# A change to a kernel

A Trainium2 kernel in Tile for eight cores. Each change is traced through the code before it is run; then its result is given, and at the end why.

## The inputs

From the reference program:

~~~python
D_MODEL = 1024
BATCH = 1
SEQ = 512
DEPTH = 2
CONV_CH = D_MODEL // 4
CONV_WIDTH = 31
MOBA_HEADS = 4
MOBA_HEAD_DIM = D_MODEL // 16
MOBA_WIDTH = MOBA_HEADS * MOBA_HEAD_DIM
MOBA_BLOCK = 256
MOBA_TOPK = 3
MOBA_Q_CHUNK = 64
GLA_HEADS = 4
GLA_WIDTH = D_MODEL // 2
GLA_DV = GLA_WIDTH // GLA_HEADS
GLA_DK = GLA_DV // 2
GLA_GATE_RANK = 16
GLA_TAU = 16.0
GLA_CHUNK = 32
MIX_WIDTH = CONV_CH + MOBA_WIDTH + GLA_WIDTH
D_FF = 2816
FFN_CONV_WIDTH = 3
NORM_EPS = 1e-6
NEG_INF = -1e30
COL_A = 2 * CONV_CH
COL_B = 3 * MOBA_WIDTH
COL_C_Q = GLA_HEADS * GLA_DK
COL_C_K = GLA_HEADS * GLA_DK
COL_C_V = GLA_WIDTH
COL_C_G = GLA_GATE_RANK
COL_C_R = GLA_WIDTH
COL_C = COL_C_Q + COL_C_K + COL_C_V + COL_C_G + COL_C_R
IN_COLS = COL_A + COL_B + COL_C
kernel_name = "hybrid_conformer_moba_gla_convffn"
_drawn_inputs = setup_float32
def setup_float32(seed: int = 0) -> dict:
    key = jax.random.key(0)
    ks = jax.random.split(key, 20)
    f32 = jnp.float32
    n = lambda k, shape, s: jax.random.normal(k, shape, f32) * s
    return {
        "x": n(ks[0], (BATCH, SEQ, D_MODEL), 1.0),
        "norm_mix_g": 1.0 + n(ks[1], (DEPTH, D_MODEL), 0.05),
        "w_in": n(ks[2], (DEPTH, D_MODEL, IN_COLS), D_MODEL ** -0.5),
        "conv_w": n(ks[3], (DEPTH, CONV_WIDTH, CONV_CH), CONV_WIDTH ** -0.5),
        "conv_b": n(ks[4], (DEPTH, CONV_CH), 0.02),
        "conv_ln_g": 1.0 + n(ks[5], (DEPTH, CONV_CH), 0.05),
        "conv_ln_b": n(ks[6], (DEPTH, CONV_CH), 0.02),
        "moba_out_g": 1.0 + n(ks[7], (DEPTH, MOBA_WIDTH), 0.05),
        "gla_gate_w": n(ks[8], (DEPTH, GLA_GATE_RANK, GLA_HEADS * GLA_DK), GLA_GATE_RANK ** -0.5),
        "gla_gate_b": n(ks[9], (DEPTH, GLA_HEADS * GLA_DK), 0.1),
        "gla_out_g": 1.0 + n(ks[10], (DEPTH, GLA_WIDTH), 0.05),
        "w_out": n(ks[11], (DEPTH, MIX_WIDTH, D_MODEL), MIX_WIDTH ** -0.5),
        "norm_ffn_g": 1.0 + n(ks[12], (DEPTH, D_MODEL), 0.05),
        "ffn_w_up": n(ks[13], (DEPTH, D_MODEL, 2 * D_FF), D_MODEL ** -0.5),
        "ffn_conv_w": n(ks[14], (DEPTH, FFN_CONV_WIDTH, 2 * D_FF), FFN_CONV_WIDTH ** -0.5),
        "ffn_conv_b": n(ks[15], (DEPTH, 2 * D_FF), 0.02),
        "ffn_w_down": n(ks[16], (DEPTH, D_FF, D_MODEL), D_FF ** -0.5),
        "final_g": 1.0 + n(ks[17], (D_MODEL,), 0.05),
    }
def setup_float32(seed=0):
    import zlib
    import numpy as np
    out = dict(_drawn_inputs(seed))
    spreads = {}
    factors = {'conv_b': 3.122, 'conv_ln_b': 5.706, 'ffn_conv_b': 2.952}
    for name, (base, spread) in spreads.items():
        noise = np.random.default_rng([zlib.crc32(name.encode()), seed]).standard_normal(out[name].shape)
        drawn = base * np.exp(spread * noise) if base else spread * noise
        out[name] = __import__('jax').numpy.asarray(drawn.astype(out[name].dtype))
    for name, factor in factors.items():
        out[name] = (out[name] * factor).astype(out[name].dtype)
    return out
def setup_inputs():
    return {k: jnp.asarray(v).astype(jnp.bfloat16) for k, v in setup_float32(0).items()}
~~~

## The kernel

This version passes the check below. Parts that the changes do not touch are left out, as marked.

~~~python
import ml_dtypes
import numpy as np
import concourse.bass as bass
from concourse import mybir
ALL = ("core_a", "core_b", "hbm")
PAIR = ("core_a", "core_b")
T = 256
EPS = 1e-6
LEAD = 1e4
def input_shard_spec():
    return {
        "norm_ffn_g": (None, ALL),
        "final_g": (ALL,),
        "conv_w": (None, None, ALL),
        "conv_b": (None, ALL),
        "conv_ln_g": (None, ALL),
        "conv_ln_b": (None, ALL),
        "gla_gate_w": (None, None, PAIR),
        "gla_gate_b": (None, PAIR),
        "w_out": (None, None, ALL),
        "ffn_w_down": (None, None, ALL),
    }
def _tables():
    p = np.arange(128)
    ident = np.eye(128)
    ones = np.ones((128, 128))
    cmask = np.where(p[None, :] <= p[:, None], 0.0, -1e30)
    gmask = ((p[:, None] // 32 == p[None, :] // 32) & (p[:, None] <= p[None, :])).astype(float)
    kmask = (p[:, None] // 32 == np.arange(4)[None, :]).astype(float)
    rep = (p[:, None] % 32 == np.arange(32)[None, :]).astype(float)
    return np.concatenate([ident, ones, cmask, gmask, kmask, rep], axis=1).astype(ml_dtypes.bfloat16)
def _ftables():
    t = np.arange(T)
    sm = np.broadcast_to((t % 32 != 0).astype(float), (128, T))
    es = np.where(np.arange(128) < 64, -1.0 / 16, 1.0 / 16)[:, None]
    mh = np.full((128, 4), -0.5)
    km = (np.arange(128)[:, None] // 32 == np.arange(4)[None, :]).astype(float)
    return np.concatenate([sm, es, mh, km], axis=1).astype(np.float32)
class VAP:
    def __init__(self, root, chain, rep):
        self.root, self.chain, self.rep = root, chain, rep
    def __getitem__(self, key):
        return VAP(self.root, self.chain + [("__getitem__", (key,), {})], self.rep[key])
    def _do(self, name, a, k):
        return VAP(self.root, self.chain + [(name, a, k)], getattr(self.rep, name)(*a, **k))
    def rearrange(self, *a, **k):
        return self._do("rearrange", a, k)
    def unsqueeze(self, *a):
        return self._do("unsqueeze", a, {})
    def to_broadcast(self, *a):
        return self._do("to_broadcast", a, {})
    def real(self):
        ap = self.root.view(self.root.bank)
        for name, a, k in self.chain:
            ap = getattr(ap, name)(*a, **k)
        return ap
class VT:
    def __init__(self, banks, shape, dtype, bf):
        self.banks, self.shape, self.dtype, self.bf = banks, shape, dtype, bf
        self.bank = None
        self.todo = 0
        self.ops = []
    def view(self, b):
        n = 1
        for s in self.shape[1:]:
            n *= s
        t = self.banks[b][:]
        if self.dtype == self.bf:
            t = t.bitcast(self.bf)
        t = t[0 : self.shape[0], 0:n]
        if len(self.shape) == 3:
            t = t.rearrange("p (a b) -> p a b", a=self.shape[1])
        return t
    def __getitem__(self, key):
        return VAP(self, [], self.view(0))[key]
class Op:
    def __init__(self, idx):
        self.idx = idx
        self.alts = []
        self.reads, self.writes = [], []
        self.preds, self.succs = set(), []
        self.vts = []
        self.table = None
        self.dma = 0.0
        self.lat = 0.0
        self.after = 0.0
        self.eng = None
        self.issued = 0.0
        self.prio = 0.0
        self.boost = 0.0
        self.lead = 0.0
        self.done = None
def _fsize(ap):
    n = 1
    for s in ap.shape[1:]:
        n *= s
    return n
class Rec:
    ENG = ("PE", "DVE", "ACT", "Pool", "SP")
    def __init__(self, nc, engines, mybir):
        self.nc, self.engines = nc, engines
        self.ops = []
        self.lead = 0.0
        self.acc = {}
        self.grp = None
        self.alt = None
        self.bf = mybir.dt.bfloat16
        self.f32 = mybir.dt.float32
        A = mybir.ActivationFunctionType
        self.tables = {A.Softplus: "sp", A.Exp: "et", A.Tanh: "et"}
    def rep(self, ap):
        return ap.rep if isinstance(ap, VAP) else ap
    def box(self, ap):
        r = self.rep(ap)
        key = ("v", id(ap.root)) if isinstance(ap, VAP) else r.tensor.name
        es = 4 if "32" in str(r.dtype) else 2
        (ps, pc), *rest = [list(x) for x in r.ap]
        p0, off = divmod(r.offset, ps)
        starts = [off]
        run = 1
        for s, c in sorted(([s, c] for s, c in rest if s), key=lambda v: v[0]):
            if s == run and len(starts) == 1:
                run *= c
            else:
                starts = [o + s * i for o in starts for i in range(c)]
        m = 0
        for o in starts:
            a, z = o * es // 4, -(-(o + run) * es // 4)
            m |= ((1 << (z - a)) - 1) << a
        return key, (p0, p0 + pc, m)
    def is_ap(self, x):
        return isinstance(x, VAP) or hasattr(x, "tensor")
    def cost(self, eng, m, a, k):
        out = k.get("out", a[0] if a else None)
        aps = [x for x in list(a) + list(k.values()) if self.is_ap(x)]
        n = _fsize(self.rep(out))
        psum = any(isinstance(x, VAP) for x in aps)
        wide = [self.rep(x) for x in aps if _fsize(self.rep(x)) > 4]
        n = max(_fsize(self.rep(x)) for x in aps)
        allbf = all(x.dtype == self.bf for x in wide)
        cols = sum(1 for q in ("scale", "bias", "scalar", "scalar1", "scalar2") if self.is_ap(k.get(q)))
        if eng == "PE":
            rhs = a[2] if m == "matmul" else a[1]
            return max(27.0, 0.513 * (_fsize(self.rep(rhs)) if m == "matmul" else 128))
        if eng == "ACT":
            return (51 if isinstance(k["in_"], VAP) else 94) + 0.833 * n + 93 * (cols + ("accum_out" in k))
        if eng == "DVE":
            if m == "memset":
                return 15 + 0.3 * n
            base = 65.0 + 61 * cols + (65 if "accum_out" in k else 0)
            if m in ("tensor_copy", "tensor_scalar"):
                return base + ((0.52 if allbf else 1.04) if psum else (0.27 if allbf else 0.53)) * n
            if m == "tensor_tensor":
                return base + (0.53 if allbf and not psum else 1.04) * n
            if m == "tensor_tensor_scan":
                return base + 2.02 * n
            return base + 1.04 * n
        if eng == "Pool":
            if m == "memset":
                return 30.0
            if n <= 4:
                return 346 + 159 * n
            return 60 + 2.21 * n + 170 * cols
        return 50.0
    def call(self, eng, m, a, k):
        if self.alt is not None:
            self.alt.append((eng, m, a, k))
            return
        if self.grp is not None:
            self.grp.append((eng, m, a, k))
            return
        return self.add([(eng, [(m, a, k)])])
    def add(self, alts, reads=None, writes=None):
        op = Op(len(self.ops))
        op.lead = self.lead
        for eng, calls in alts:
            op.alts.append((eng, calls, sum(self.cost(eng, m, a, k) for m, a, k in calls)))
        for m, a, k in [x for _, calls in alts for x in calls]:
            if m == "ag":
                op.writes.append(a[0])
                op.reads.append(a[1])
                continue
            for i, x in enumerate(a):
                if self.is_ap(x):
                    (op.writes if i == 0 else op.reads).append(x)
            for n, x in k.items():
                if self.is_ap(x):
                    (op.writes if n in ("out", "accum_out") else op.reads).append(x)
            if alts[0][0] == "ACT" and m == "activation" and k["func"] in self.tables:
                op.table = self.tables[k["func"]]
        for lst, wr in ((op.reads, False), (op.writes, True)):
            for ap in lst:
                r = self.rep(ap)
                if "DRAM" in str(r.space) and not isinstance(ap, VAP):
                    continue
                key, b = self.box(ap)
                hist = self.acc.setdefault(key, [])
                keep = []
                for o, w, hb in hist:
                    ov = b[0] < hb[1] and hb[0] < b[1] and (b[2] & hb[2]) != 0
                    if ov and (w or wr) and o is not op:
                        op.preds.add(o)
                    covered = wr and o is not op and b[0] <= hb[0] and hb[1] <= b[1] and (hb[2] & ~b[2]) == 0
                    if not covered:
                        keep.append((o, w, hb))
                keep.append((op, wr, b))
                self.acc[key] = keep
                if isinstance(ap, VAP) and ap.root not in op.vts:
                    op.vts.append(ap.root)
        for v in op.vts:
            v.ops.append(op)
        self.ops.append(op)
        return op
    def pre(self, dst, done):
        op = Op(len(self.ops))
        op.done = done
        key, b = self.box(dst)
        self.acc.setdefault(key, []).append((op, True, b))
        op.alts = [("SP", [], 0.0)]
        self.ops.append(op)
    def group(self):
        return _Group(self)
    def flex(self, *fns):
        self.alt = []
        for f in fns:
            f()
        alts, self.alt = self.alt, None
        return self.add([(e, [(m, a, k)]) for e, m, a, k in alts])
    def vt(self, shape, dtype):
        return VT(self.banks, shape, dtype, self.bf)
    LAT = {"PE": 197.0, "DVE": 140.0, "ACT": 160.0, "Pool": 80.0, "SP": 60.0}
    KEEP = 0.6
    BIAS = {"DVE": 200.0, "ACT": 0.0, "Pool": 0.0}
    SELF = {"PE": 0.0, "DVE": 127.0, "ACT": 140.0, "Pool": 100.0, "SP": 0.0}
    def schedule(self):
        ops = self.ops
        for o in ops:
            for p in o.preds:
                p.succs.append(o)
            for v in o.vts:
                v.todo += 1
        for o in reversed(ops):
            d = min(x[2] for x in o.alts)
            best = o.lead
            for s in o.succs:
                best = max(best, s.prio)
            o.prio = d + o.lat + o.dma + 100.0 + best
        npred = {o: len(o.preds) for o in ops}
        fin, feng = {}, {}
        free = dict(self.free)
        cur_table = None
        dma_free = self.dma_free
        hw = []
        bank_free = [0.0] * 8
        bank_eng = [None] * 8
        bank_used = [False] * 8
        ready = {e: [] for e in self.ENG}
        rdy = {}
        def push(o):
            for e, _, _ in o.alts:
                ready[e].append(o)
        def data_ready(o, e):
            t = o.after
            for p in o.preds:
                if p.eng == e == "Pool" and o.dma:
                    t = max(t, p.issued)
                elif p.lat or p.dma:
                    t = max(t, fin[p])
                else:
                    t = max(t, fin[p] + (self.SELF[e] if feng[p] == e else self.LAT[feng[p]]))
            return t
        def bank_for(e, n):
            c = sorted((bank_free[b] + (self.SELF[e] if bank_eng[b] == e else self.LAT.get(bank_eng[b], 0.0)), b) for b in range(7) if not bank_used[b])
            return c[:n] if len(c) >= n else None
        left = len(ops)
        seq = []
        for o in ops:
            if o.done is not None:
                fin[o], feng[o] = o.done, "SP"
                o.lat = 1.0
                left -= 1
                for s in o.succs:
                    npred[s] -= 1
        for o in ops:
            if not npred[o] and o.done is None:
                push(o)
        while left:
            best = None
            for e in self.ENG:
                cand = []
                for o in ready[e]:
                    t = max(free[e], data_ready(o, e))
                    need = [v for v in o.vts if v.bank is None]
                    if need:
                        bk = bank_for(e, len(need))
                        if bk is None:
                            continue
                        t = max(t, bk[-1][0])
                    dur = next(d for x, _, d in o.alts if x == e)
                    if e == "ACT" and o.table and o.table != cur_table:
                        t = max(t, free[e] + 1290.0)
                    if e == "SP":
                        if len(hw) >= 8:
                            t = max(t, hw[-8])
                    cand.append((t, dur, o))
                if not cand:
                    continue
                tmin = min(c[0] for c in cand)
                t, dur, o = max((c for c in cand if c[0] <= tmin + 40.0), key=lambda c: (c[2].prio + c[2].boost, -c[2].idx))
                if len(o.alts) > 1:
                    end = t + dur + self.BIAS[e]
                    other = min(max(free[x], data_ready(o, x)) + d + self.BIAS[x] for x, _, d in o.alts if x != e)
                    if other < end:
                        rest = [c for c in cand if c[2] is not o]
                        if not rest:
                            best = min(best, (t + 1e-3, e, o, dur), key=lambda b: b[0]) if best else (t + 1e-3, e, o, dur)
                            continue
                        tmin = min(c[0] for c in rest)
                        t, dur, o = max((c for c in rest if c[0] <= tmin + 40.0), key=lambda c: (c[2].prio + c[2].boost, -c[2].idx))
                if best is None or t < best[0]:
                    best = (t, e, o, dur)
            assert best is not None, "schedule stuck"
            t, e, o, dur = best
            for v in o.vts:
                if v.bank is None:
                    v.bank = bank_for(e, 1)[0][1]
                    bank_used[v.bank] = True
            end = t + dur
            free[e] = end
            if e == "ACT" and o.table:
                cur_table = o.table
            done = end
            o.issued = end
            if o.dma or o.lat:
                s = max(end, dma_free)
                dma_free = s + o.dma
                done = s + o.dma + o.lat
                if e == "SP":
                    hw.append(done)
            fin[o], feng[o] = done, e
            o.start, o.eng, o.end = t, e, done
            for v in o.vts:
                v.todo -= 1
                if not v.todo:
                    bank_used[v.bank] = False
                    bank_free[v.bank], bank_eng[v.bank] = done, e
            for x, _, _ in o.alts:
                ready[x].remove(o)
            for s in o.succs:
                npred[s] -= 1
                if not npred[s]:
                    push(s)
            seq.append(o)
            left -= 1
        self.length = max(fin.values())
        pe = sorted((o for o in seq if o.eng == "PE"), key=lambda o: o.start)
        last = self.free["PE"]
        for o in pe + [None]:
            gap = (o.start if o else last) - last
            for i in range(int(gap * self.KEEP / 131.0)):
                f = Op(-1)
                f.alts, f.eng, f.start = [("PE", [self.idle], 131.0)], "PE", last + 131.0 * i
                seq.append(f)
            if o:
                last = o.start + o.alts[0][2]
        self.order = sorted(seq, key=lambda o: (o.start, o.idx))
    def emit(self, ag):
        def res(x):
            return x.real() if isinstance(x, VAP) else x
        for o in self.order:
            calls = next(c for e, c, _ in o.alts if e == o.eng)
            for m, a, k in calls:
                a = [res(x) for x in a]
                k = {n: res(x) for n, x in k.items()}
                if m == "ag":
                    ag(*a)
                else:
                    getattr(self.engines[o.eng], m)(*a, **k)
class _Group:
    def __init__(self, rec):
        self.rec = rec
    def __enter__(self):
        self.rec.grp = []
    def __exit__(self, *exc):
        calls, self.rec.grp = self.rec.grp, None
        if exc[0] is None:
            self.rec.add([(calls[0][0], [(m, a, k) for _, m, a, k in calls])])
class Eng:
    def __init__(self, rec, name):
        self._r, self._n = rec, name
    def __getattr__(self, m):
        return lambda *a, **k: self._r.call(self._n, m, a, k)
def kernel(tc, ins, outs):
    nc = tc.nc
    bf = mybir.dt.bfloat16
    f32 = mybir.dt.float32
    i32 = mybir.dt.int32
    A = mybir.ActivationFunctionType
    ALU = mybir.AluOpType
    AX = mybir.AxisListType
    out = outs[0]
    JW = (128, 128, 96)
    R = Rec(nc, {"PE": nc.tensor, "DVE": nc.vector, "ACT": nc.scalar, "Pool": nc.gpsimd, "SP": nc.sync}, mybir)
    V, S, P, PE, SP = (Eng(R, n) for n in ("DVE", "ACT", "Pool", "PE", "SP"))
    import contextlib
    stack = contextlib.ExitStack()
    with stack:
        cp = stack.enter_context(tc.sbuf_pool(name="const", bufs=1))
        ps = stack.enter_context(tc.psum_pool(name="ps", bufs=1))
        R.banks = [ps.tile([128, 512], f32, name=f"bank{i}") for i in range(7)]
        idle = ps.tile([128, 512], f32, name="idle")
        stack.enter_context(tc.manual_schedule())
        rings = {}
        def wk(shape, dt, name, c, bufs=1):
            key = (name, c)
            if key not in rings:
                rings[key] = [[cp.tile(shape, dt, name=f"{name}_{c}_{i}") for i in range(bufs)], 0]
            ring = rings[key]
            ring[1] += 1
            return ring[0][(ring[1] - 1) % bufs]
        def copy(out, in_):
            R.flex(lambda: V.tensor_copy(out=out, in_=in_), lambda: S.copy(out=out, in_=in_))
        tabd = nc.inline_tensor(_tables())
        ftabd = nc.inline_tensor(_ftables())
        NT = 128 * 4 + 4 + 32
        tab = cp.tile([128, NT], bf, name="tab")
        ftab = cp.tile([128, T + 9], f32, name="ftab")
        ident = tab[:, 0:128]
        ones = tab[:, 128:256]
        cmask = tab[:, 256:384]
        gmask = tab[:, 384:512]
        kmask = ftab[:, T + 5 : T + 9]
        rep = tab[:, 516:548]
        smask = ftab[:, 0:T]
        escale = ftab[:, T : T + 1]
        mh = cp.tile([128, 4], f32, name="mh")
        nc.vector.memset(mh[:], -0.5)
        mhalf = mh[:]
        def load(dst, src, dma, after=0.0, q="SP"):
            o = R.call(q, "dma_start", (), dict(out=dst, in_=src))
            if q == "Pool":
                o.alts = [(e, c, 500.0) for e, c, _ in o.alts]
            else:
                o.alts = [(e, c, 450.0) for e, c, _ in o.alts]
            o.dma, o.lat, o.after = dma, 1500.0, after
            o.boost = 1e7 - 1e3 * o.idx
            return o
        def gated(dst, corner, src, dma, after):
            g = R.call("Pool", "memset", (corner, 0.0), {})
            g.after = after
            g.boost = 1e6
            load(dst, src, dma)
        stga = cp.tile([128, 128], bf, name="stga")
        warm = cp.tile([128, 512], bf, name="warm")
        stg = cp.tile([128, 128], bf, name="stg")
        nc.vector.memset(warm[:], 0.0)
        nc.vector.memset(stga[:], 0.0)
        nc.vector.memset(stg[:], 0.0)
        xf = ins["x"][0].rearrange("(b p) c -> p b c", p=128)
        xtok = cp.tile([128, 4, 1024], bf, name="xtok")
        wsrc = [ins["w_in"][l].rearrange("(k p) c -> p k c", p=128) for l in range(2)]
        wgt = [cp.tile([128, 8, 16], bf, name=f"g16_{l}") for l in range(2)]
        gw = [cp.tile([16, 64], bf, name=f"gw_{l}") for l in range(2)]
        def early(eng, dst, src, done):
            eng.dma_start(out=dst, in_=src)
            R.pre(dst, done)
        early(nc.scalar, xtok[:, 0, :], xf[:, 0, :], 2900.0)
        early(nc.sync, tab[:], tabd[:], 3400.0)
        early(nc.scalar, xtok[:, 1, :], xf[:, 1, :], 3900.0)
        early(nc.sync, wgt[0][:], wsrc[0][:, :, 2304:2320], 4400.0)
        early(nc.sync, gw[0][:], ins["gla_gate_w"][0], 4450.0)
        early(nc.sync, stga[0:8, :], ins["norm_mix_g"][0].rearrange("(k c) -> k c", k=8), 4500.0)
        early(nc.sync, stga[8:10, 0:64], ins["gla_gate_b"][:, :], 4550.0)
        pid = nc.sync.partition_id()
        R.free = {"PE": 300.0, "DVE": 700.0, "ACT": 950.0, "Pool": 400.0, "SP": 3200.0}
        R.dma_free = 3300.0
        R.idle = ("matmul", (idle[:, 0:256], warm[:, 0:128], warm[:, 0:256]), dict(start=True, stop=True))
        hd = pid // 2
        pa = pid % 2
        wi = [cp.tile([128, 8, 704], bf, name=f"wi_{l}") for l in range(2)]
        wo = [cp.tile([128, 8, 128], bf, name=f"wo_{l}") for l in range(2)]
        wu = [cp.tile([128, 8, 704], bf, name=f"wu_{l}") for l in range(2)]
        wd = [cp.tile([128, 8, 3, 128], bf, name=f"wd_{l}") for l in range(2)]
        SEG = [
            (0, 64, hd * 64 + 1280, 730),
            (64, 64, hd * 64 + 1536, 730),
            (384, 32, pid * 32, 450),
            (416, 32, pid * 32 + 256, 450),
            (448, 64, pid * 64 + 1792, 730),
            (512, 64, pid * 64 + 1792 + 64 - pa * 128, 730),
            (640, 64, pid * 64 + 2320, 730),
            (256, 64, hd * 64 + 512, 730),
            (320, 64, hd * 64 + 768, 730),
            (576, 32, pid * 32 + 1024, 450),
            (608, 32, pid * 32 + 1024 + 32 - pa * 64, 450),
        ]
        def seg(l, i, after=None):
            d, n, off, dma = SEG[i]
            dst, src = wi[l][:, :, d : d + n], wsrc[l][:, :, bass.ds(off, n)]
            if after is None:
                load(dst, src, dma)
            else:
                gated(dst, wi[l][0:1, 0, d : d + 1], src, dma, after)
        def wo_parts(l):
            src = ins["w_out"][l]
            yield wo[l][0:64], wo[l][0:1, 0, 0:1], src[512:1024].rearrange("(r p) c -> p r c", p=64), 740
            yield wo[l][64:96], wo[l][64:65, 0, 0:1], src[256:512].rearrange("(r p) c -> p r c", p=32), 370
            yield wo[l][96:128], wo[l][96:97, 0, 0:1], src[0:256].rearrange("(r p) c -> p r c", p=32), 370
        def wu_parts(l):
            src = ins["ffn_w_up"][l].rearrange("(k p) c -> p k c", p=128)
            for k in range(0, 8, 2):
                for gv in range(2):
                    yield (
                        wu[l][:, k : k + 2, 352 * gv : 352 * gv + 352],
                        wu[l][0:1, k, 352 * gv : 352 * gv + 1],
                        src[:, k : k + 2, bass.ds(pid * 352 + 2816 * gv, 352)],
                        540,
                    )
        def wd_parts(l):
            src = ins["ffn_w_down"][l].rearrange("(r q) c -> q r c", q=352)
            for j in range(3):
                for r in range(0, 8, 4):
                    yield (
                        wd[l][0 : JW[j], r : r + 4, j, :],
                        wd[l][0:1, r, j, 0:1],
                        src[128 * j : 128 * j + JW[j], r : r + 4],
                        660,
                    )
        R_FFN, R_FIN, R_LG, R_LB, R_WS, R_CW, R_FT, R_FB, R_MIX = 0, 2, 3, 5, 7, 23, 39, 75, 87
        stgf = cp.tile([128, 128], bf, name="stgf")
        nc.vector.memset(stgf[:], 0.0)
        xt = cp.tile([128, 4, 128], bf, name="xt")
        cbr = cp.tile([1, 64], bf, name="cbr")
        for i in range(2):
            seg(0, i)
        load(ftab[:], ftabd[:], 400)
        for i in range(2, 6):
            seg(0, i)
        load(xtok[:, 2, :], xf[:, 2, :], 730)
        load(xtok[:, 3, :], xf[:, 3, :], 730)
        for i in range(6, 11):
# ... lines 542 to 562 left out
        for d, _, s, dm in wo_parts(0):
            load(d, s, dm)
        for d, _, s, dm in wu_parts(0):
# ... lines 566 to 576 left out
        cola = cp.tile([128, 8], f32, name="cola")
        gbn = cp.tile([128, 2], f32, name="gbn")
# ... lines 579 to 583 left out
        cols = cp.tile([128, 128], f32, name="cols")
        colb = cp.tile([128, 16], f32, name="colb")
        lnh = cp.tile([32, 4], f32, name="lnh")
        cvw = [cp.tile([128, 8, 32], bf, name=f"lm_{l}") for l in range(2)]
# ... lines 588 to 603 left out
        def prep_conv(l):
            for m0, m1, r in ((0, 1, R_CW + l), (1, 8, R_CW + 2 + 7 * l)):
                n = m1 - m0
                V.scalar_tensor_tensor(
                    out=cvw[l][:, m0:m1, :],
                    in0=cols[:, r : r + n].unsqueeze(2).to_broadcast([128, n, 32]),
                    scalar=0.5,
                    in1=rep.unsqueeze(1).to_broadcast([128, n, 32]),
                    op0=ALU.mult,
                    op1=ALU.mult,
                )
        def scale_wo(l):
            for r in range(8):
                col = colb[:, 8 * l + r : 8 * l + r + 1]
                R.flex(
                    lambda: S.activation(out=wo[l][:, r, :], in_=wo[l][:, r, :], func=A.Copy, scale=col),
                    lambda: V.tensor_scalar(out=wo[l][:, r, :], in0=wo[l][:, r, :], scalar1=col, scalar2=None, op0=ALU.mult),
                    lambda: P.tensor_scalar(out=wo[l][:, r, :], in0=wo[l][:, r, :], scalar1=col, scalar2=None, op0=ALU.mult),
                )
        def prep_z(l):
# ... lines 624 to 637 left out
        xag = {(n, c): cp.tile([128, 8, T], bf, name=f"xag{n}_{c}") for n in range(2) for c in range(2)}
        yag = {c: cp.tile([128, 8, T], bf, name=f"yag{c}") for c in range(2)}
        qag = {(n, c): cp.tile([128, 8, 2], f32, name=f"qag{n}_{c}") for n in range(2) for c in range(2)}
        sag = {c: cp.tile([128, 8, 4], f32, name=f"sag{c}") for c in range(2)}
        gag = {(c, j): cp.tile([128, 8, T], bf, name=f"gag{c}_{j}") for c in range(2) for j in range(3)}
        def allgather(dst, src, dma):
            o = R.call("Pool", "ag", (dst, src), {})
            o.alts = [(e, c, 40.0) for e, c, _ in o.alts]
            o.dma, o.lat = dma, 700.0 if dma > 100 else 900.0
            return o
        xr = {c: [cp.tile([128, T], f32, name=f"xr{c}_{i}") for i in range(2)] for c in range(2)}
        xcur = {0: 0, 1: 0}
        def rsqrt(out, x, n):
            P.tensor_tensor(out=out, in0=x, in1=mhalf[:, 0:n], op=ALU.pow)
# ... lines 652 to 665 left out
        def rstd_of_x(n, c, dt):
            ms = wk([128, 2], f32, "ms", c)
            V.tensor_reduce(out=ms[:], in_=qag[n % 2, c][:].rearrange("p r b -> p b r"), axis=AX.X, op=ALU.add)
            rs = wk([128, 2], dt, "rs" if dt == bf else "rsf", c)
            rsqrt(rs[:], ms[:], 2)
            return rs
        def bcast(rows, src, n, c, name):
            bc = R.vt([rows, n * 128], f32)
            with R.group():
                for b in range(n):
                    PE.matmul(bc[:, b * 128 : (b + 1) * 128], src[:, b : b + 1].to_broadcast([128, rows]), ident, start=True, stop=True)
            return bc
        def normed(n, c, h, off):
            rs = rstd_of_x(n, c, bf)
            bc = bcast(128, rs, 2, c, "bc")
            bcs = wk([128, T], bf, "bcs", c)
            S.copy(out=bcs[:], in_=bc[:])
            for k in range(0, 8, 2):
                V.tensor_tensor(
                    out=h[:, k : k + 2, off : off + T],
                    in0=xag[n % 2, c][:, k : k + 2, 0:T],
                    in1=bcs[:].unsqueeze(1).to_broadcast([128, 2, T]),
                    op=ALU.mult,
                )
        def first_norm(c, h):
            for b in range(2):
# ... lines 692 to 695 left out
                R.flex(
                    lambda: S.activation(out=junk, in_=xb, func=A.Square, accum_out=ss[:]),
                    lambda: V.scalar_tensor_tensor(out=junk, in0=xb, scalar=1.0, in1=xb, op0=ALU.mult, op1=ALU.mult, accum_out=ss[:]),
                )
                V.tensor_scalar(out=ss[:], in0=ss[:], scalar1=1.0 / 1024, scalar2=EPS, op0=ALU.mult, op1=ALU.add)
# ... lines 701 to 715 left out
        def residual(c):
            px = R.vt([128, 1024], bf)
            with R.group():
                for b in range(2):
                    PE.transpose(px[:, b * 128 : (b + 1) * 128], xt[:, 2 * c + b, :], ident)
            copy(xr[c][0][:], px[:, 0:T])
        lay = {}
        vtb = cp.tile([128, 4, 192], bf, name="vt")
        kTb = cp.tile([64, 512], bf, name="kT")
        Ib = cp.tile([128, 32 + 512 + 4], bf, name="I")
        V.memset(Ib[:, 0:36], 0.0)
        def mix(l, c):
# ... lines 728 to 730 left out
            L = lay.setdefault(l, {})
# ... lines 732 to 739 left out
            def proj(c0, n):
                p = R.vt([n, T], f32)
                for k0 in range(0, 8, 2):
                    with R.group():
                        for k in range(k0, k0 + 2):
                            PE.matmul(p[:], w[:, k, c0 : c0 + n], h[:, k, :], start=(k == 0), stop=(k == 7))
                return p
# ... lines 747 to 751 left out
            E = wk([128, T], f32, "E", c)
# ... lines 753 to 763 left out
            kg = wk([64, T], bf, "kg", c)
            R.flex(lambda: V.tensor_copy(out=kg[:], in_=qk[64:128, :]), lambda: S.copy(out=kg[:], in_=qk[64:128, :]))
            rst = wk([128, 2, 64], bf, "rst", c)
            for b in range(2):
# ... lines 768 to 778 left out
            R.flex(
                lambda: S.activation(out=qT[:], in_=pm[0:64, :], func=A.Copy, scale=0.125),
                lambda: V.tensor_scalar(out=qT[:], in0=pm[0:64, :], scalar1=0.125, scalar2=None, op0=ALU.mult),
            )
            copy(kT[:, t0 : t0 + T], pm[64:128, :])
            yb = wk([128, 2, 32], f32, "yb", c)
            spay = wk([128, 4], f32, "spay", c)
            for b in range(2):
# ... lines 787 to 794 left out
                R.flex(
                    lambda: S.activation(out=yj[:], in_=pc[:], func=A.Square, accum_out=spay[:, 2 + b : 3 + b]),
                    lambda: V.scalar_tensor_tensor(out=yj[:], in0=yb[:, b, :], scalar=1.0, in1=yb[:, b, :], op0=ALU.mult, op1=ALU.mult, accum_out=spay[:, 2 + b : 3 + b]),
                )
            allgather(sag[c][:], spay[:], 50.0)
# ... lines 800 to 806 left out
            for i in range(4):
                R.flex(
                    lambda: V.tensor_scalar(out=kgm[:, :, i, :], in0=pk[:, :, 64:128], scalar1=kmask[:, i : i + 1], scalar2=None, op0=ALU.mult),
                    lambda: S.activation(out=kgm[:, :, i, :], in_=pk[:, :, 64:128], func=A.Copy, scale=kmask[:, i : i + 1]),
                )
            pat = R.vt([128, 2, 128], f32)
# ... lines 813 to 819 left out
            for b in range(2):
# ... lines 821 to 828 left out
                for i in range(4):
                    t = b * 128 + i * 32
                    U = wk([64, 128], f32, "U", 0, 4)
# ... lines 832 to 850 left out
            for b in range(2):
# ... lines 852 to 857 left out
                nm = wk([128, 1], f32, f"nm{b}", c)
                V.tensor_reduce(out=nm[:], in_=sc[:, 0 : nk * 128], axis=AX.X, op=ALU.max, negate=True)
                pr_ = wk([128, 512], bf, f"prob{b}", c)
                S.activation(out=pr_[:, 0 : nk * 128], in_=sc[:, 0 : nk * 128], func=A.Exp, bias=nm[:], accum_out=lsum[:, b : b + 1])
# ... lines 862 to 877 left out
            for b in range(2):
                R.flex(
                    lambda: V.tensor_scalar(out=yt[:, b, 64:96], in0=o2[:, b, 0:32], scalar1=mrs[:, b : b + 1], scalar2=None, op0=ALU.mult),
                    lambda: S.activation(out=yt[:, b, 64:96], in_=o2[:, b, 0:32], func=A.Copy, scale=mrs[:, b : b + 1]),
                )
            pyt = R.vt([96, 1024], bf)
# ... lines 884 to 894 left out
            V.scalar_tensor_tensor(out=var[:], in0=cs4[:, 2:4], scalar=1.0 / 256, in1=m2[:], op0=ALU.mult, op1=ALU.subtract)
            V.tensor_scalar(out=var[:], in0=var[:], scalar1=0.0, scalar2=1e-5, op0=ALU.max, op1=ALU.add)
            crs = wk([128, 2], f32, "crs", c)
            rsqrt(crs[:], var[:], 2)
# ... lines 899 to 909 left out
            R.flex(
                lambda: V.tensor_scalar(out=t2[:], in0=pcT[:, 0:T], scalar1=lng, scalar2=lnb, op0=ALU.mult, op1=ALU.add),
                lambda: S.activation(out=t2[:], in_=pcT[:, 0:T], func=A.Identity, scale=lng, bias=lnb),
            )
            V.scalar_tensor_tensor(out=ypay[96:128, :], in0=t3[:], scalar=1.0, in1=t2[:], op0=ALU.add, op1=ALU.mult)
# ... lines 915 to 924 left out
        def ffn(l, c):
# ... lines 926 to 934 left out
            for j in range(3):
# ... lines 936 to 955 left out
                R.flex(
                    lambda: V.tensor_tensor(out=gm[0:w], in0=conv[0][0:w], in1=conv[1][0:w], op=ALU.mult),
                    lambda: P.tensor_tensor(out=gm[0:w], in0=conv[0][0:w], in1=conv[1][0:w], op=ALU.mult),
                )
                g = wk([128, T], bf, "g", c, 2)
# ... lines 961 to 1003 left out
        R.schedule()
        nsem = sum(1 for o in R.ops if o.done is None and o.alts[0][1][0][0] == "ag")
        cc = stack.enter_context(
            tc.collective(
# ... lines 1008 to 1013 left out
        def send(dst, src):
            s = sems.pop(0)
            inc = cc.remote_dma_broadcast_einops(dst, src, remote_sem=s, repeat="R p f -> S p R f")
            cc.wait_inc(s, inc, acquire=[dst])
        R.emit(send)
~~~

## The check

Each version is built for the chip and then run in the instruction-level simulator with its race detector on. The run must end, and the outputs must be finite and agree with the reference within bounds. A version can fail by a data race, a semaphore race, a deadlock, NaN or inf, wrong values, a read of memory that it has not written, or a refusal by the build. The simulator fills memory that was never written with NaN and refuses most reads of bytes that still belong to an earlier tile. Tile gives a tile its slot at its first write; tiles of one tag take their slots in the order in which the code first writes them, while other ready work may be reordered; a deadlock over slots is found when the kernel is built.

## Change 1, to the kernel above

~~~diff
--- before.py
+++ after.py
@@ -7,6 +7,7 @@
 T = 256
 EPS = 1e-6
 LEAD = 1e4
+WAIT = 40.0
 def input_shard_spec():
     return {
         "norm_ffn_g": (None, ALL),
@@ -298,7 +299,9 @@
                         t = max(t, bk[-1][0])
                     dur = next(d for x, _, d in o.alts if x == e)
                     if e == "ACT" and o.table and o.table != cur_table:
-                        t = max(t, free[e] + 1290.0)
+                        s = max(free[e], t - 1290.0)
+                        dur += max(t, free[e] + 1290.0) - s
+                        t = s
                     if e == "SP":
                         if len(hw) >= 8:
                             t = max(t, hw[-8])
@@ -306,7 +309,7 @@
                 if not cand:
                     continue
                 tmin = min(c[0] for c in cand)
-                t, dur, o = max((c for c in cand if c[0] <= tmin + 40.0), key=lambda c: (c[2].prio + c[2].boost, -c[2].idx))
+                t, dur, o = max((c for c in cand if c[0] <= tmin + WAIT), key=lambda c: (c[2].prio + c[2].boost, -c[2].idx))
                 if len(o.alts) > 1:
                     end = t + dur + self.BIAS[e]
                     other = min(max(free[x], data_ready(o, x)) + d + self.BIAS[x] for x, _, d in o.alts if x != e)
@@ -316,7 +319,7 @@
                             best = min(best, (t + 1e-3, e, o, dur), key=lambda b: b[0]) if best else (t + 1e-3, e, o, dur)
                             continue
                         tmin = min(c[0] for c in rest)
-                        t, dur, o = max((c for c in rest if c[0] <= tmin + 40.0), key=lambda c: (c[2].prio + c[2].boost, -c[2].idx))
+                        t, dur, o = max((c for c in rest if c[0] <= tmin + WAIT), key=lambda c: (c[2].prio + c[2].boost, -c[2].idx))
                 if best is None or t < best[0]:
                     best = (t, e, o, dur)
             assert best is not None, "schedule stuck"
@@ -338,7 +341,7 @@
                 if e == "SP":
                     hw.append(done)
             fin[o], feng[o] = done, e
-            o.start, o.eng, o.end = t, e, done
+            o.start, o.eng, o.end = end - next(d for x, _, d in o.alts if x == e), e, done
             for v in o.vts:
                 v.todo -= 1
                 if not v.todo:
~~~

### Trace

1. Hunks in order.
 - `WAIT = 40.0`: a module constant, no buffer.
 - The ACT table branch of `schedule`: `t` becomes `s`, and `dur` grows by the delay.
 - Two window tests: `40.0` becomes `WAIT`.
 - `o.start`: `t` becomes `end` minus the operation's cost on the chosen engine.

 No tile, shape, tag or operand changes. What may move includes each engine's order, the engine that a `flex` operation gets, the banks that VTs get, and the order of sends.

2. `WAIT`. Is it defined where it is read? It is a module global, read inside a method and equal to 40.0, so both windows are as before. Neither `kernel` nor `schedule` binds that name locally. Closed.

3. The table branch with numbers. Take `free["ACT"]` = 5000, data ready at 5200, cost 300.
 - Old: t = max(5200, 6290) = 6290, end 6590.
 - New: s = max(5000, 3910) = 5000; dur = 300 + 6290 - 5000 = 1590; end 6590.
 - Data late, t = 9000: old start 9000, end 9300. New s = 7710, dur = 300 + 9000 - 7710 = 1590, end 9300.

 The end is the same for the same state. What differs is that the candidate competes at 5000 rather than 6290, so ACT may switch tables earlier or more often. `cur_table` changes only at commit, so the cost is still computed against the real last table.

4. Does the early `s` let an operation be emitted before its data? `self.order = sorted(seq, key=lambda o: (o.start, o.idx))` uses `o.start`, not `s`. With the last hunk, start = 6590 - 300 = 6290 in the first case and 9000 in the second, the old values. In general it is max(t, free + 1290), at or above `data_ready`. Had `t` been stored, the late case would sort at 7710, ahead of a producer ending near 9000; `end - next(d ...)` closes that.

5. Rounding: (t + d) - d can differ from t by about 1e-11. Can a consumer then sort before its producer? A consumer starts at `fin[p]` or later, or at `p.issued` for a Pool DMA. Each is at least the producer's cost after its start: PE 27, Pool memset 30, a send 40, a load 450. The zero `SELF["PE"]` still leaves those 27. `pre` operations have cost 0.0 but are never appended to `seq`; their DMAs were issued beforehand. Rounding cannot invert an edge.

6. Bank reuse. An ACT table operation is now committed while others with smaller real starts are still pending. If it is the last user of a VT, the code sets `bank_free[v.bank], bank_eng[v.bank] = done, e` with done = 6590. A later taker has t at or above that plus a latency, so it is emitted afterwards. If the operation itself takes a bank, `t = max(t, bk[-1][0])` comes before the table branch, so its real start still follows the former user. In both cases two lifetimes of one bank keep their order in the emitted list, and Tile builds its waits from that list.

7. Can the new order stick at `assert best is not None`? Seven banks may be held by half-finished VTs. The printed table functions, such as the Exp into `pr_`, read a VT already banked and write SBUF, so committing them early takes no new bank and can release one. A different order downstream could still fill the banks; the printed lines show no such cycle, and the full list cannot be formed.

8. Accumulation. `proj` splits k into pairs with `start=(k == 0)`; each pair writes the same `p[:]`, so `acc` chains them. In `bcast` both matmuls are single groups. The Trainium skill's PSUM page says that a second open group's `first_mm` in the same bank and quadrant clears the first's bits. Disjoint columns of one VT have no edge, so interleaved multi-matmul groups would be exposed to a new order. The users of `pat` and `o2` are left out, so nothing is shown either way.

9. Work rings. `wk` reuses tiles in recording order and `acc` holds WAR and WAW edges by tensor name, so any order honouring `preds` is safe for `U` (4 buffers), `pr_` and `nm`.

10. Sends. `sems.pop(0)` runs in emitted order. Nothing in `schedule` depends on `pid`, so all cores use one order. `nsem` counts operations and is unchanged. The reuse of `sag` across layers must follow the peers' reads; those reads feed later payloads, a dataflow ordering not tied to start times, though the sending code is partly left out.

11. Idle fillers: `gap` uses the new start. A gap of -1e-11 gives `int` 0 and no filler. Fillers write only `idle`, outside the seven banks.

12. Weighing: the change alters priorities while keeping a valid topological emission. The riskiest new item is the early commit at `s`, closed by the recomputed `o.start`. Residual risk lies in schedule-dependent hazards, namely bank exhaustion and interleaved groups, neither shown. The forecast is a pass.

Verdict before the run: it passes the check (chance of passing: 88 in 100).

### Result

The version passed the check.

## Why change 1 passed

A near version read memory that it had not written, or went out of bounds:

~~~text
concourse.bass_interp.WorkerFailure: Worker process crashed during simulation: 1 (exit code 1), 3 (exit code 1), 4 (exit code 1), 5 (exit code 1), 6 (exit code 1), 7 (exit code 1), 8 (exit code 1)
Worker 1 raised RuntimeError: Attempt to read data for sbuf tensor cs_0_0_188 (id: 68) accessed memory that's uninitialized
(The other workers' errors are in this exception's `raised`, and on stderr.)
~~~

From that version to this one:

~~~diff
--- before.py
+++ after.py
@@ -342,5 +342,5 @@
                     hw.append(done)
             fin[o], feng[o] = done, e
-            o.start, o.eng, o.end = t, e, done
+            o.start, o.eng, o.end = end - next(d for x, _, d in o.alts if x == e), e, done
             for v in o.vts:
                 v.todo -= 1
~~~

`emit` walks `sorted(seq, key=lambda o: (o.start, o.idx))`, so `o.start` alone fixes program order. The reads and writes that Tile orders follow that order, and an operation emitted ahead of its producer has no earlier write to wait for. The sort key is in the code; that a dependency follows the order of the calls is how Tile tracks reads and writes.

The table branch now sets `t = s`, up to 1290 before the data is ready, and adds the difference to `dur`. With `free` 5000, data at 9000 and cost 300, the candidate competes at 7710 and ends at 9300. `end - next(d for x, _, d in o.alts if x == e)` turns that back into 9000, after its producers. The kernel before the change stored `t`, which was then the true start, already held back by `free[e] + 1290.0`.

The near version differs only in storing `t`, so the same operation sorts at 7710, ahead of any producer that starts between 7710 and 9000. The message says `cs_0_0_188` was read uninitialized. By the naming in `wk` it is ring `cs`, chain 0, buffer 0. The pair is not named. Only an operation with a table (Softplus, Exp or Tanh) sorts earlier than its real start, so one of these read `cs` ahead of the operation that writes it; both lines are left out. The wrong order is in the emitted program, not a simulator rule.

On a chip. No chip run of this version is shown, and a pass in the simulator leaves that open.

The trace in hindsight. The forecast was right. Step 4 decided it: it worked out 7710 against 9000 and named the line the near version lacks. Its numbers and those of step 3 recount correctly. Step 8 is false on one point, which does not change the forecast: it says that the users of `o2` are left out, while the reads of `o2` into `yt` are printed; its writers are left out.

Step 6 leaves a gap: it treats a table operation that is a bank's last committed user, or that takes a bank. If another user commits later but ends earlier, `bank_free` gets the earlier end. The passing run shows no harm from this here; other schedules were not run.

Step 7 calls the input of the Exp into `pr_` a VT, but the line defining `sc` is left out. Steps 8 and 10 also rest partly on left-out lines. The pass settles the scheduler assertion of step 7 and, for this schedule, the interleaved groups of step 8.

To carry over. When a list scheduler lets an operation compete earlier than its data and pads its duration, check that the key used to sort the emitted program is the real start, not the competing time. Check also what other bookkeeping, such as when a bank is freed, assumed that operations commit in start order.
